# A change to a kernel

A Trainium2 kernel in raw Bass. Each change is traced through the code before it is run; then its result is given, and at the end why.

## The inputs

From the reference program:

~~~python
D_MODEL = 1024
BATCH = 1
SEQ = 512
DEPTH = 1
GLA_HEADS = 4
GLA_DK = D_MODEL // 8
GLA_DV = D_MODEL // 4
GLA_GATE_RANK = 16
GLA_TAU = 16.0
GLA_CHUNK = 64
GLA_K_WIDTH = GLA_HEADS * GLA_DK
GLA_V_WIDTH = GLA_HEADS * GLA_DV
ATT_GROUPS = ((128, 1), (512, 4), (2048, 16))
ATT_HEADS_PER_GROUP = 8
ATT_HEAD_DIM = 64
ATT_BLOCK = 128
ROT_DIM = ATT_HEAD_DIM // 4
ROPE_THETA = 500000.0
ATT_QKV_WIDTH = len(ATT_GROUPS) * ATT_HEADS_PER_GROUP * ATT_HEAD_DIM
ATT_OUT_WIDTH = ATT_HEADS_PER_GROUP * ATT_HEAD_DIM
IN_SPLIT_SIZES = (GLA_K_WIDTH, GLA_K_WIDTH, GLA_V_WIDTH, GLA_V_WIDTH, GLA_GATE_RANK,
                  ATT_QKV_WIDTH, ATT_QKV_WIDTH, ATT_QKV_WIDTH, D_MODEL, D_MODEL)
IN_WIDTH = sum(IN_SPLIT_SIZES)
N_EXPERTS = 32
TOP_K = 4
EXPERT_FF = D_MODEL
SWIGLU_LIMIT = 7.0
SWIGLU_ALPHA = 1.702
MOE_BLOCK = 128
EPS = 1e-5
kernel_name = 'hybrid_gla_dilated_attn_moe'
_drawn_inputs = setup_inputs
def setup_inputs(seed: int = 0) -> dict:
    key = jax.random.key(seed)
    ks = jax.random.split(key, 17)
    def nrm(k, shape, scale):
        return jax.random.normal(k, shape, jnp.float32) * scale
    return {
        'x': nrm(ks[0], (BATCH, SEQ, D_MODEL), 1.0),
        'norm_mix_g': 1.0 + nrm(ks[1], (DEPTH, D_MODEL), 0.02),
        'w_in': nrm(ks[2], (DEPTH, D_MODEL, IN_WIDTH), D_MODEL ** -0.5),
        'gla_gate_up': nrm(ks[3], (DEPTH, GLA_GATE_RANK, GLA_K_WIDTH), GLA_GATE_RANK ** -0.5),
        'gla_gate_bias': nrm(ks[4], (DEPTH, GLA_K_WIDTH), 0.1),
        'gla_norm_g': 1.0 + nrm(ks[5], (DEPTH, GLA_DV), 0.02),
        'w_branch_gla': nrm(ks[6], (DEPTH, GLA_V_WIDTH, D_MODEL), GLA_V_WIDTH ** -0.5),
        'w_branch_att': nrm(ks[7], (DEPTH, ATT_OUT_WIDTH, D_MODEL), ATT_OUT_WIDTH ** -0.5),
        'w_mix_out': nrm(ks[8], (DEPTH, D_MODEL, D_MODEL), D_MODEL ** -0.5),
        'norm_ffn_g': 1.0 + nrm(ks[9], (DEPTH, D_MODEL), 0.02),
        'router_w': nrm(ks[10], (DEPTH, D_MODEL, N_EXPERTS), D_MODEL ** -0.5),
        'router_b': nrm(ks[11], (DEPTH, N_EXPERTS), 0.01),
        'expert_w_gate_up': nrm(ks[12], (DEPTH, N_EXPERTS, D_MODEL, 2 * EXPERT_FF), D_MODEL ** -0.5),
        'expert_b_gate_up': nrm(ks[13], (DEPTH, N_EXPERTS, 2 * EXPERT_FF), 0.01),
        'expert_w_down': nrm(ks[14], (DEPTH, N_EXPERTS, EXPERT_FF, D_MODEL), EXPERT_FF ** -0.5),
        'expert_b_down': nrm(ks[15], (DEPTH, N_EXPERTS, D_MODEL), 0.01),
        'norm_final_g': 1.0 + nrm(ks[16], (D_MODEL,), 0.02),
    }
def setup_inputs(seed=0):
    import zlib
    import numpy as np
    out = dict(_drawn_inputs(seed))
    spreads = {}
    factors = {'expert_b_gate_up': 8.0, 'expert_b_down': 8.0, 'norm_final_g': 2.859}
    for name, (base, spread) in spreads.items():
        noise = np.random.default_rng([zlib.crc32(name.encode()), seed]).standard_normal(out[name].shape)
        drawn = base * np.exp(spread * noise) if base else spread * noise
        out[name] = jnp.asarray(drawn.astype(out[name].dtype))
    for name, factor in factors.items():
        out[name] = (out[name] * factor).astype(out[name].dtype)
    return out
~~~

## The kernel

This version passes the check below. Parts that the changes do not touch are left out, as marked.

~~~python
import math
from contextlib import ExitStack, contextmanager
import numpy as np
import concourse.bass as bass
from concourse import mybir
F32 = mybir.dt.float32
F32R = mybir.dt.float32r
I32 = mybir.dt.int32
U32 = mybir.dt.uint32
ALU = mybir.AluOpType
ACT = mybir.ActivationFunctionType
AX = mybir.AxisListType
P = 128
SEQ, D_MODEL = 512, 1024
NB = SEQ // P
KT = D_MODEL // P
HALF_KT = KT // 2
COLS = 512
# ... lines 19 to 23 left out
ATT_HEADS, HEAD_DIM, ROT_DIM, ROPE_THETA = 8, 64, 16, 500000.0
RES = 4
ATT_OUT = ATT_HEADS * HEAD_DIM
ATT_QKV = len(ATT_GROUPS) * ATT_OUT
# ... lines 28 to 35 left out
COL_AV = COL_AQ + 2 * ATT_QKV
COL_GATE = COL_AV + ATT_QKV
# ... lines 38 to 40 left out
def shape_constants():
    c = {}
    c["identity"] = np.eye(P, dtype=np.float32)
    half = ROT_DIM // 2
# ... lines 45 to 75 left out
class Chain:
    def __init__(self, engine, semaphore):
        self.engine, self.semaphore, self.at, self.n = engine, semaphore, 0, 0
    def __call__(self, instruction):
        instruction.then_inc(self.semaphore, 1)
        self.n += 1
        self.engine.wait_ge(self.semaphore, self.at + self.n)
    def enter(self, i, per_iteration):
        self.before = self.at + self.n
        self.at, self.n = self.before + i * per_iteration, 0
    def leave(self, iterations, per_iteration):
        assert self.n == per_iteration, (self.n, per_iteration)
        self.at, self.n = self.before + iterations * per_iteration, 0
class Kernel:
    def __init__(self, nc, t):
        self.nc, self.t, self.groups = nc, t, 0
    def sem(self, name):
        handle = self.nc.alloc_semaphore(name=name)
        if self.stage_sems is not None:
            self.stage_sems.append(handle)
        return handle
# ... lines 97 to 104 left out
    def sb(self, stack, name, shape, dt=F32):
        return stack.enter_context(self.nc.sbuf_tensor(name, shape, dt))
    def build(self):
        nc = self.nc
        with ExitStack() as top:
            self.stage_sems = None
            self.psum = top.enter_context(nc.psum_tensor("psum", [P, 8, COLS], F32))
            self.bank = [self.psum[:, i, :] for i in range(8)]
            self.chain_sem = {e: self.sem(f"chain_{e}") for e in ("pe", "act", "dve", "pool", "sp")}
            self.chain = {}
            self.loaded = [self.sem(f"chunk_loaded{c}") for c in range(2)]
            self.hi_done = [self.sem(f"chunk_hi_done{c}") for c in range(2)]
            self.lo_done = [self.sem(f"chunk_lo_done{c}") for c in range(2)]
            self.chunk_used = self.sem("chunk0_used")
            self.bank_full = [self.sem(f"bank_full{b}") for b in range(NB)]
            self.bank_free = [self.sem(f"bank_free{b}") for b in range(NB)]
            self.ident = self.sb(top, "identity_sb", [P, P])
            self.rank = self.sb(top, "rank_in_expert", [P, NB, N_EXPERTS])
            self.place = self.sb(top, "place_in_further", [P, NB, N_EXPERTS])
            self.block_expert = self.sb(top, "further_block_expert", [P, self.FURTHER], I32)
# ... lines 125 to 130 stand in the diff
                self.mixer(mixer)
            with ExitStack() as late:
                self.pairs = self.sb(late, "token_and_weight", [P, NB, N_EXPERTS, 4], F32R)
                self.down_bias = self.sb(late, "down_bias_hi_lo_hi", [3 * N_EXPERTS, D_MODEL], F32R)
                self.weightsT = self.sb(late, "weightsT_hi_hi_lo", [3 * N_EXPERTS, SEQ], F32R)
                with ExitStack() as further:
                    self.further_memory(further)
                with ExitStack() as moe:
# ... lines 139 to 141 left out
                    self.rowsT = [self.sb(moe, n, [P, KT, P], F32R) for n in ("rowsT_hi", "rowsT_lo")]
                    self.actT = [self.sb(moe, n, [P, KT, P], F32R) for n in ("activationsT_hi", "activationsT_lo")]
                    self.chunk_loaded = [self.sem(f"expert_chunk_loaded{j}") for j in range(self.RING)]
# ... lines 145 to 156 left out
                    self.moe = {n: self.sem("moe_" + n) for n in (
                        "tables_in", "weight_rows", "weights_turned", "hi", "lo", "slots_free", "gu", "sig", "p", "act",
# ... lines 159 to 161 left out
                    self.residual_stored, self.normed_stored = self.sem("residual_stored"), self.sem("normed_stored")
                    self.out_stored = self.sem("out_stored")
# ... lines 164 to 166 left out
                    with self.stage() as s:
                        self.experts(s)
    def link(self, name, engine):
        c = self.chain.setdefault(name, Chain(engine, self.chain_sem[name]))
# ... lines 171 to 177 stand in the diff
        with ExitStack() as s:
            self.gla(s)
# ... lines 180 to 188 stand in the diff
        self.whi = [self.sb(stack, f"chunk_hi{c}", [P, HALF_KT, COLS], F32R) for c in range(2)]
        self.wlo = [self.sb(stack, f"chunk_lo{c}", [P, HALF_KT, COLS], F32R) for c in range(2)]
    def load_group(self, sp, g, source):
        for c in range(2):
            sp.wait_ge(self.lo_done[c], g)
            sp.dma_start(self.raw[c][:], source(c)).then_inc(self.loaded[c], 16)
    def split_hi(self, act, g, c):
        act.wait_ge(self.loaded[c], g * 16 + 16)
        act.wait_ge(self.bank_full[NB - 1] if c else self.chunk_used, g)
        act.copy(self.whi[c][:], self.raw[c][:]).then_inc(self.hi_done[c], 1)
    def split_lo(self, dve, g, c):
        dve.wait_ge(self.hi_done[c], g + 1)
        dve.tensor_tensor(self.wlo[c][:], self.raw[c][:], self.whi[c][:].bitcast(F32),
                          ALU.subtract).then_inc(self.lo_done[c], 1)
    def multiply_group(self, pe, g, tokens, weights_stay=False, lhs=None, between=None, ready=None):
        for c in range(2):
            pe.wait_ge(self.lo_done[c], g + 1)
            if ready:
                ready(c)
            for b in range(NB):
                if c == 0:
                    pe.wait_ge(self.bank_free[b], g)
                last = self.multiply_block(pe, c, b, self.bank[b], tokens, weights_stay, lhs)
                if c == 1:
                    last.then_inc(self.bank_full[b], 1)
# ... lines 214 to 217 left out
    def multiply_block(self, pe, c, b, bank, tokens, weights_stay=False, lhs=None):
        x_hi, x_lo = lhs or (self.x_hi, self.x_lo)
        for kk in range(HALF_KT):
            k = HALF_KT * c + kk
            hi, lo = self.whi[c], self.wlo[c]
# ... lines 223 to 231 left out
    def w_in_chunk(self, col):
        def source(c):
            return self.t["w_in"][0, c * HALF_KT * P:(c + 1) * HALF_KT * P, bass.ds(col, COLS)].rearrange(
                "(k p) n -> p k n", p=P)
        return source
# ... lines 237 to 240 left out
    def residue(b):
        return slice(b, SEQ, RES)
    def run_groups(self, kind, engine, base, n, source=None, tokens=None, weights_stay=False, lhs=None,
                   evacuate=None, next_split=False):
        def step(i, last):
            g = base + i
            if kind == "load":
                self.load_group(engine, g, lambda c: source(i)(c))
            elif kind == "multiply":
                self.multiply_group(engine, g, tokens, weights_stay, lhs)
            else:
                split = self.split_hi if kind == "hi" else self.split_lo
                more = next_split or not last
                if more:
                    split(engine, g + 1, 0)
                if evacuate:
                    for b in range(NB):
                        engine.wait_ge(self.bank_full[b], g + 1)
                        evacuate(i, b).then_inc(self.bank_free[b], 1)
                if more:
                    split(engine, g + 1, 1)
        start, n = n if isinstance(n, tuple) else (0, n)
        if kind in ("load", "multiply"):
            with engine.Fori(start, n) as i:
                step(i, False)
        else:
            if n - start > 1:
                with engine.Fori(start, n - 1) as i:
                    step(i, False)
            step(n - 1, True)
    def gla(self, stack):
        nc, t = self.nc, self.t
        H, L = GLA_HEADS, SEQ
# ... lines 274 to 279 stand in the diff
        decay = self.sb(stack, "chunk_decays", [P, H, N_CHUNKS])
        with self.stage() as s:
            self.gla_stage(s, qk, v, sg, b_sum, mask, kd, decay)
    def gla_stage(self, stack, qk, v, sg, b_sum, mask, kdT, decay):
        nc, t = self.nc, self.t
        H, L = GLA_HEADS, SEQ
        GROUPS_QK, GROUPS_V, GROUPS_R = 2 * GLA_K_WIDTH // COLS, GLA_V_WIDTH // COLS, GLA_V_WIDTH // COLS
        base = self.groups
        base_r, base_v = base + GROUPS_QK, base + GROUPS_QK + GROUPS_R
        self.groups = base_att = base_v + GROUPS_V
        C, STEPS, LAST_UPDATE = GLA_CHUNK, 2 * NB, N_CHUNKS - 1
        z = kdT
        keep = self.sb(stack, "scan_keep_sb", [P, H * L])
        w_lr = self.sb(stack, "w_lr", [P, KT, P])
        w_lr_hi = self.sb(stack, "w_lr_hi", [P, KT, GLA_RANK], F32R)
        w_lr_lo = self.sb(stack, "w_lr_lo", [P, KT, GLA_RANK], F32R)
# ... lines 296 to 306 left out
        soft = self.yg[:, 0:H, :]
        grow, shrink = self.yg[:, 0:H, :], self.yg[:, H:2 * H, :]
        by_chunk = lambda ap: ap.rearrange("p (c n) -> p c n", n=GLA_CHUNK)
        x_in = [self.sem(f"x_in{b}") for b in range(NB)]
        ident_in, g_in, squared, mean_done, powed = (self.sem(n) for n in (
            "identity_in", "norm_mix_g_in", "x_squared", "x_mean_done", "x_powed"))
        scaled, turned, xh_done, xl_done = (self.sem(n) for n in ("x_scaled", "x_turned", "xh_done", "xl_done"))
        small_in, lr_in, mask_in = self.sem("gla_small_in"), self.sem("w_lr_in"), self.sem("gla_mask_in")
        lr_hi, lr_lo, lr_full, lr_out = (self.sem(n) for n in ("lr_hi_done", "lr_lo_done", "lr_full", "lr_out"))
        z_full, z_out, soft_done = (self.sem(n) for n in ("z_full", "z_out", "soft_done"))
        summed, to_end, grown, shrunk, end_grown, kd_done, decays_done = (self.sem("gla_" + n) for n in (
            "summed", "to_end", "grown", "shrunk", "end_grown", "kd_done", "decays_done"))
        at = self.sb(stack, "products_masked", [P, 3, 2, P])
# ... lines 320 to 327 left out
        S = {n: self.sem("gla_" + n) for n in (
# ... lines 329 to 345 left out
        with nc.Block() as block:
            @block.sync
            def _(sp):
# ... lines 349 to 359 left out
                for j in range(2):
                    sp.dma_start(mask[:, j, :], t["gla_mask"]).then_inc(mask_in, 16)
# ... lines 362 to 379 left out
            def _(pe):
# ... lines 381 to 400 left out
                def updates(d):
# ... lines 402 to 408 left out
                    for j in range(2):
                        for c in chunks(n):
                            half = slice(c % 2 * C, (c % 2 + 1) * C)
# ... lines 412 to 490 left out
            def _(act):
# ... lines 492 to 511 left out
                self.run_groups("hi", act, base, GROUPS_QK, next_split=True,
                                evacuate=lambda i, b: act.copy(qk[:, i, b, :] if isinstance(i, int) else
# ... lines 514 to 517 left out
                self.run_groups("hi", act, base_r, GROUPS_R, next_split=True,
                                evacuate=lambda i, b: act.activation(sg[:, b, bass.ds(i * COLS, COLS)],
# ... lines 520 to 571 left out
            def _(dve):
# ... lines 573 to 577 left out
                def lo(i):
# ... lines 579 to 606 left out
                def decays(h):
# ... lines 608 to 613 left out
                    dve.wait_ge(self.bank_free[h], base + 2)
                    dve.tensor_tensor(kdT[:, h, :], qk[:, 1, h, :], kdT[:, h, :], ALU.mult).then_inc(kd_done, 1)
                    dve.wait_ge(shrunk, h + 1)
                    dve.wait_ge(kd_done, h + 1)
                    dve.tensor_tensor(qk[:, 1, h, :], qk[:, 1, h, :], shrink[:, h, :], ALU.mult).then_inc(decays_done, 1)
                def gate_rows(i):
                    for b in range(NB):
                        dve.wait_ge(self.bank_free[b], base_r + i + 1)
# ... lines 622 to 630 left out
                for h in range(H):
                    b_c = by_chunk(b_sum[:, h, :])
                    dve.tensor_tensor(by_chunk(kdT[:, h, :]), b_c[:, :, GLA_CHUNK - 1:].to_broadcast([P, N_CHUNKS, GLA_CHUNK]),
                                      b_c, ALU.subtract).then_inc(to_end, 1)
# ... lines 635 to 694 left out
                        mask_products(d + 2)
                mean_squares(STEPS - 1)
                norm(STEPS - 1)
                self.split_lo(dve, base_att, 1)
# ... lines 699 to 711 stand in the diff
        self.groups = base_gate = base_v + G
# ... lines 713 to 719 stand in the diff
        neg_a = self.sb(stack, "att_negated", [P, 2, ATT_KEYS])
        neg_b = self.h[:, NB // 2:, :].rearrange("p b n -> p (b n)")
        neg = [neg_a[:, 0, :], neg_a[:, 1, :], neg_b[:, 0:ATT_KEYS], neg_b[:, ATT_KEYS:2 * ATT_KEYS]]
# ... lines 723 to 726 left out
        low = self.sb(stack, "att_minus_max", [P, BUFS])
        den = self.sb(stack, "att_sum", [P, BUFS])
        inv = self.sb(stack, "att_inverse_sum", [P, BUFS])
        S = {n: self.sem("att_" + n) for n in ("scores", "max_done", "exp_done", "inverted", "probs_done", "probs_turned",
                                               "probsT_a", "probsT_b", "pv_done", "pair_out")}
        mask_in = [self.sem(f"att_mask_in{i}") for i in range(2)]
        SCALE = HEAD_DIM ** -0.5
        scores = [self.psum[:, 4 + 2 * u:6 + 2 * u, :].rearrange("p a n -> p (a n)") for u in range(2)]
        flat = lambda ap: ap.rearrange("p a n -> p (a n)")
        half = lambda h: slice(h * HEAD_DIM, (h + 1) * HEAD_DIM)
        with nc.Block() as block:
# ... lines 738 to 743 stand in the diff
                    self.load_group(sp, base + i, lambda c: self.w_in_chunk(COL_AQ + COLS * i)(c))
# ... lines 745 to 751 stand in the diff
                    for b in range(NB):
                        pe.wait_ge(rotated, NB * i + b + 1)
                        pe.wait_ge(stored, NB * i)
                        for d in range(HALF_KT):
                            last = pe.transpose(self.bank[4 + b][:, d * P:(d + 1) * P],
                                                row[:, b, d * P:(d + 1) * P], self.ident[:])
                        last.then_inc(turned, 1)
                def score(j):
                    r, p = divmod(j, HEADS // 2)
                    by4 = slice(r, SEQ, RES)
                    if j:
# ... lines 763 to 775 stand in the diff
                    pe.wait_ge(S["probs_done"], m + 1)
                    if m:
                        pe.wait_ge(S["probsT_a"], m)
                        pe.wait_ge(S["probsT_b"], m)
                    else:
                        pe.wait_ge(self.bank_free[0], base_gate)
                        pe.wait_ge(self.bank_free[1], base_gate)
# ... lines 783 to 787 left out
                def values(j):
# ... lines 789 to 793 left out
                    else:
                        pe.wait_ge(self.bank_free[2 + j], base_gate)
                    for i in range(TILES):
                        for h in range(2):
                            cols = half(2 * p + h)
                            val = v[:, 0, i, cols] if i < NB else v[:, i - NB + 1, r, cols]
                            last = pe.matmul(self.bank[2 + j % 2][half(h), 0:P], val, pT[:, (2 * j + h) % T_BUFS, i, :],
                                             start=(i == 0), stop=(i == TILES - 1))
                    last.then_inc(S["pv_done"], 1)
                def qk_group(i, before=None):
                    self.multiply_group(pe, base + i, self.block_of, between=before)
                def gate_blocks(c, blocks):
                    pe.wait_ge(self.lo_done[c], base_gate + 1)
                    for b in blocks:
                        last = self.multiply_block(pe, c, b, self.bank[4 + b], None, weights_stay=True)
                        if c:
                            last.then_inc(self.bank_full[b], 1)
                    return last
                with pe.Fori(1, 2 * G) as i:
                    qk_group(i, lambda: turn_rows(i - 1))
                self.multiply_group(pe, base_v, self.block_of, between=lambda: turn_rows(2 * G - 1))
# ... lines 815 to 817 left out
                for j in range(PAIRS):
# ... lines 819 to 822 left out
                    if j + 2 < PAIRS:
                        score(j + 2)
                    elif j + 2 == PAIRS:
                        pe.wait_ge(S["max_done"], 2 * PAIRS)
                        gate_blocks(0, range(NB)).then_inc(self.chunk_used, 1)
                gate_blocks(1, (0, 1))
                values(PAIRS - 1)
                gate_blocks(1, (2, 3))
            @block.scalar
            def _(act):
# ... lines 833 to 842 stand in the diff
                    if m >= BUFS:
                        act.wait_ge(S["inverted"], m - BUFS + 1)
                    act.activation(neg[u], neg[u], ACT.Exp, bias=low[:, u:u + 1], scale=-1.0,
                                   accum_out=den[:, u:u + 1]).then_inc(S["exp_done"], 1)
                def probsT_a(m):
                    act.wait_ge(S["probs_turned"], 2 * m + 1)
                    if m >= T_BUFS:
                        act.wait_ge(S["pv_done"], (m - T_BUFS) // 2 + 1)
                    act.copy(flat(pT[:, m % T_BUFS, 0:NB, :]), self.bank[0]).then_inc(S["probsT_a"], 1)
                def pair_out(j):
# ... lines 853 to 858 stand in the diff
                        exps(0)
                        exps(1)
                    for b in range(NB):
                        act.wait_ge(self.bank_full[b], base_v + i + 1)
                        act.copy(v[:, i, b, :], self.bank[b]).then_inc(self.bank_free[b], 1)
                    if i + 1 < G:
                        self.split_hi(act, base_v + i + 1, 1)
                for j in range(PAIRS):
                    probsT_a(2 * j)
                    if j + 1 < PAIRS:
# ... lines 869 to 873 left out
                    if j + 2 == PAIRS:
                        self.split_hi(act, base_gate, 1)
                self.split_hi(act, base_gate + 1, 0)
                pair_out(PAIRS - 1)
# ... lines 878 to 884 stand in the diff
                        dve.wait_ge(self.bank_free[b], base + i + 1)
                        dve.wait_ge(rotated, NB * i + b)
                        dve.tensor_tensor(turn[:, 0], heads[:, :, 0:ROT_DIM], table(0, ROT_DIM), ALU.mult).then_inc(prod, 1)
                        dve.tensor_tensor(turn[:, 1, :, 0:HALF], heads[:, :, HALF:ROT_DIM], table(ROT_DIM, HALF),
                                          ALU.mult).then_inc(prod, 1)
                        dve.tensor_tensor(turn[:, 1, :, HALF:], heads[:, :, 0:HALF], table(ROT_DIM + HALF, HALF),
                                          ALU.mult).then_inc(prod, 1)
                        dve.wait_ge(prod, 3 * (NB * i + b + 1))
# ... lines 893 to 907 stand in the diff
                        dve.wait_ge(mask_in[r % 2], 16)
                    dve.wait_ge(S["scores"], m + 1)
                    if m >= BUFS:
                        dve.wait_ge(S["probs_turned"], 2 * (m - BUFS + 1))
                        dve.wait_ge(S["exp_done"], m - BUFS + 1)
                    dve.tensor_tensor_reduce(out=neg[u], in0=scores[m % 2][:, 0:ATT_KEYS], in1=mask[:, r % 2, :],
                                             scale=-SCALE, scalar=3.0e38, op0=ALU.add, op1=ALU.min,
                                             accum_out=low[:, u:u + 1]).then_inc(S["max_done"], 1)
# ... lines 916 to 928 left out
                with dve.Fori(2 * G + 1, 3 * G) as i:
                    for c in range(2):
                        self.split_lo(dve, base + i, c)
                self.split_lo(dve, base_gate, 0)
# ... lines 933 to 956 left out
    def mix_and_route(self, stack):
        nc, t = self.nc, self.t
        GATES, GLA, MIX = 2 * D_MODEL // COLS, D_MODEL // COLS, D_MODEL // COLS
        base = self.groups
# ... lines 961 to 966 left out
        S = {n: self.sem("mix_" + n) for n in ("y_hi", "y_lo", "x_in", "att_gated", "added", "merged_hi", "merged_lo",
                                               "gates_ready")}
        att_full = [self.sem(f"att_branch_full{b}") for b in range(NB)]
# ... lines 970 to 986 left out
        low = self.sb(stack, "minus_top", [P, NB])
# ... lines 988 to 993 left out
        before = self.sb(stack, "before_r", [P, P], F32R)
# ... lines 995 to 998 left out
        half = self.sb(stack, "minus_half2", [P, 1])
# ... lines 1000 to 1006 left out
        with nc.Block() as block:
# ... lines 1008 to 1061 left out
            def _(pe):
# ... lines 1063 to 1072 left out
                for c in range(2):
                    pe.wait_ge(self.lo_done[c], base_att + 1)
                    for b in range(NB):
# ... lines 1076 to 1083 left out
                        last.then_inc(self.bank_full[b] if c else att_full[b], 1)
# ... lines 1085 to 1089 left out
                self.multiply_group(pe, base_mix, self.block_of,
                                    ready=lambda c: pe.wait_ge(S["merged_lo"], HALF_KT * (c + 1)))
                def mix_block(c, b):
                    pe.wait_ge(self.lo_done[c], last_mix + 1)
                    if c == 0:
                        pe.wait_ge(self.bank_free[b], last_mix)
                    last = self.multiply_block(pe, c, b, self.bank[b], self.block_of)
                    if c:
                        last.then_inc(self.bank_full[b], 1)
                def turn(n):
                    b, f = divmod(n, 2)
                    pe.wait_ge(self.bank_free[b], base_mix + 1 + f)
# ... lines 1102 to 1106 left out
                    last.then_inc(R["turned"], 1)
# ... lines 1108 to 1157 left out
            def _(act):
                def gate_out(i, b):
                    return act.activation(gate[:, bass.ds(4 * i + b, 1), :].rearrange("p a n -> p (a n)"),
                                          self.bank[b], ACT.Sigmoid)
                for b in range(NB):
# ... lines 1163 to 1168 stand in the diff
                    act.wait_ge(self.bank_free[b], base + GATES)
                act.sem_inc(S["gates_ready"], 1)
                for g in range(base_gla, base_mix + 1):
                    self.split_hi(act, g, 0)
                    self.split_hi(act, g, 1)
                    if g > base_gla:
                        self.merged_hi(act, S, merged, g - 1 - base_gla)
                self.split_hi(act, last_mix, 0)
                self.split_hi(act, last_mix, 1)
                act.wait_ge(R["bias_in"], 7 * 16)
                act.copy(bias[:], raw_bias).then_inc(R["bias_hi"], 1)
                act.copy(down_bias[:], raw_down).then_inc(R["bias_hi"], 1)
                def square(b, i):
                    act.wait_ge(self.bank_free[b], base_mix + i + 1)
                    act.wait_ge(self.lo_done[1], last_mix + 1)
                    act.activation(hn[b][:, COLS_OF(i)], h[:, b, COLS_OF(i)], ACT.Square,
                                   accum_out=ss[:, b, i:i + 1]).then_inc(R["squared"], 1)
                def hT_out(n):
                    act.wait_ge(R["turned"], n + 1)
                    act.wait_ge(self.lo_done[0], last_mix + 1)
                    if n >= 4:
                        act.wait_ge(R["routed"], n - 3)
                    at = n % 4 % 2 * HALF_KT
                    act.copy(hT[:, n // 2 % 2, at:at + HALF_KT, :],
                             self.bank[4 + n % 2].rearrange("p (k n) -> p k n", n=P)).then_inc(R["hT_out"], 1)
                def exps(b):
                    act.wait_ge(R["low"], b + 1)
                    act.activation(ex[:, b, :], top[:, b, 0:TOP_K], ACT.Exp, bias=low[:, b:b + 1],
                                   accum_out=tot[:, b:b + 1]).then_inc(R["exps"], 1)
                    act.activation(ex_all[:, b, :], logits[:, b, :], ACT.Exp, bias=low[:, b:b + 1]).then_inc(R["exps"], 1)
# ... lines 1199 to 1215 left out
                act.wait_ge(self.bank_full[NB - 1], last_mix + 1)
# ... lines 1217 to 1221 left out
                for n, part_ in enumerate((1, 1, 2)):
                    act.copy(self.weight_rows[:, :, n, :], self.pairs[:, :, :, part_].bitcast(F32)).then_inc(E_S["weight_rows"], 1)
            @block.vector
            def _(dve):
                self.split_lo(dve, base + 1, 1)
                for n, (lo, y, hi) in enumerate(((ya_lo, self.ya, ya_hi), (yg_lo, self.yg, yg_hi))):
                    dve.wait_ge(S["y_hi"], n + 1)
                    dve.tensor_tensor(lo[:], y[:], hi[:].bitcast(F32), ALU.subtract).then_inc(S["y_lo"], 1)
# ... lines 1230 to 1234 left out
                for c in range(2):
                    for b in range(NB):
                        m = NB * c + b
                        dve.wait_ge(self.bank_full[b] if c else att_full[b], base_att + 1 if c else 1)
                        dve.tensor_tensor(merged[:, m, :], gate[:, KT + m, :], self.bank[b] if c else self.bank[4 + b],
                                          ALU.mult).then_inc(self.bank_free[b] if c else S["att_gated"], 1)
                    self.split_lo(dve, base_gla, c)
                for i in range(GLA):
                    self.split_lo(dve, base_gla + i + 1, 0)
                    for b in range(NB):
                        m = NB * i + b
                        dve.wait_ge(self.bank_full[b], base_gla + i + 1)
                        if m >= 2:
                            dve.wait_ge(S["added"], m - 1)
                        dve.tensor_tensor(part[:, m % 2], gate[:, m, :], self.bank[b], ALU.mult).then_inc(self.bank_free[b], 1)
                        dve.wait_ge(self.bank_free[b], base_gla + i + 1)
                        dve.wait_ge(S["att_gated"], NB)
                        dve.wait_ge(self.bank_free[b], base_gla)
# ... lines 1253 to 1280 left out
                    dve.tensor_scalar(low[:, b:b + 1], top[:, b, 0:1], -1.0, None, ALU.mult).then_inc(R["low"], 1)
# ... lines 1282 to 1285 left out
                def weigh(b, n):
                    at = slice(b, b + n)
# ... lines 1288 to 1295 left out
                def rank(bank, blocks):
                    n = len(blocks)
                    at = bank[:, 0:n * E].rearrange("p (b n) -> p b n", n=E)
# ... lines 1299 to 1360 left out
    CHUNKS, PER_HALF, WIDE = 12, 4, 1024
    RING, SLOTS = 8, 4
# ... lines 1363 to 1376 left out
    def hi(self, act, c, i=0):
# ... lines 1378 to 1380 left out
    def lo(self, dve, c, i=0):
        s = c % self.SLOTS
        dve.wait_ge(self.moe["hi"], self.PER_TURN * i + c + 1)
        dve.tensor_tensor(self.expert_lo[s][:], self.expert_ring[c % self.RING][:], self.expert_hi[s][:].bitcast(F32), ALU.subtract).then_inc(self.moe["lo"], 1)
# ... lines 1385 to 1410 left out
    def gather(self, pool, e, u, first=False):
# ... lines 1412 to 1435 left out
    def experts(self, stack):
        nc, t = self.nc, self.t
        E, W, GU, BODY, TURN, SLOTS, RING = N_EXPERTS, self.WIDE, self.GU, self.PER_BODY, self.PER_TURN, self.SLOTS, self.RING
# ... lines 1439 to 1444 left out
        hi, lo, list_hot, list_rows, list_index, pick_bias, gather = (
# ... lines 1446 to 1452 left out
        half = self.sb(stack, "minus_half3", [P, 1])
        S = self.moe
# ... lines 1455 to 1461 left out
        def scatter(pool, e, u, first=False):
# ... lines 1463 to 1487 left out
        def turned_lo(dve, e, hi_done, done, hi_t, dst):
            for f in range(2):
                at = slice(HALF_KT * f, HALF_KT * (f + 1))
# ... lines 1491 to 1493 left out
        def gate_up_bias(pe, u):
            for m, bank in enumerate(h_banks):
                at = slice(m % 2 * 2 * E, (m % 2 + 1) * 2 * E)
# ... lines 1497 to 1549 left out
        def gate_sigmoid(act, e, first=False):
# ... lines 1551 to 1554 left out
        def rows_out(act, e0, i, u):
            e = i * self.UNROLL + e0
            for m in range(2):
                act.wait_ge(S["slots_free"], TURN * i + self.body_chunk(e0, BODY - 1) + 1 + SLOTS)
                if e0:
                    act.wait_ge(S["scattered"], 16 * e)
                act.activation(y[:, m * COLS:(m + 1) * COLS], y_banks[m], ACT.Copy,
                               scale=weight[u][:, 0:1]).then_inc(S["y_out"], 1)
# ... lines 1563 to 1574 left out
        def swiglu_in(dve, e, c, i, first=False):
# ... lines 1576 to 1586 left out
        def swiglu_out(dve, e, first=False):
# ... lines 1588 to 1638 left out
        PEELED, LAST = 2, E - 1
# ... lines 1640 to 1648 left out
        with nc.Block() as block:
            @block.sync
            def _(sp):
# ... lines 1652 to 1677 left out
                for m in range(2):
                    at = slice(m * COLS, (m + 1) * COLS)
# ... lines 1680 to 1704 left out
            def _(act):
# ... lines 1706 to 1712 left out
                first = self.body_chunk(LAST, 0)
# ... lines 1714 to 1732 left out
            def _(dve):
# ... lines 1734 to 1748 left out
                first = self.body_chunk(LAST, 0)
# ... lines 1750 to 1754 left out
                for m, bank in enumerate(last_banks):
                    at = slice(m * COLS, (m + 1) * COLS)
# ... lines 1757 to 1778 left out
            def _(pe):
# ... lines 1780 to 1796 left out
                first = self.body_chunk(LAST, 0)
# ... lines 1798 to 1819 left out
    def further_memory(self, stack):
        E, W, RING = N_EXPERTS, self.WIDE, 4
        F = self.further = {}
# ... lines 1823 to 1841 left out
        F["half"] = self.sb(stack, "minus_half4", [P, 1])
    def further_blocks(self):
        nc, t = self.nc, self.t
        E, N, W, RING = N_EXPERTS, self.CHUNKS, self.WIDE, 4
        wgu, wd = t["expert_w_gate_up"][0], t["expert_w_down"][0]
        F = self.further
        ring, bias, rows, xT, gv, uv, sg, a, aT, y, hot = (F[n] for n in (
            "ring", "bias", "rows", "xT", "gv", "uv", "sg", "a", "aT", "y", "hot"))
        slot_no, starts, one, pick, place, none, index, weight, squares, ss, rs, half = (F[n] for n in (
            "slot_no", "starts", "one", "pick", "place", "none", "index", "weight", "squares", "ss", "rs", "half"))
        S = {n: self.sem("further_" + n) for n in (
            "in", "cleared", "place", "hot", "listed", "none", "index", "gathered", "x_turned", "xT", "picked", "used",
            "h_full", "split", "sig", "p", "act", "a_turned", "aT", "y_full", "y_out", "scattered", "passed", "half_set",
            "total_out", "squared", "means", "powed", "done")}
        total, total_in = self.total_sb, self.sem("further_total_in")
        loaded = [self.sem(f"further_loaded{j}") for j in range(RING)]
        flat = lambda ap: ap.rearrange("p k n -> p (k n)")
        def when_any(engine, body, first=None, then=None):
# ... lines 1860 to 1871 left out
        def further_sp(sp):
# ... lines 1873 to 1880 left out
            def body(i):
                e = expert_of(sp, i)
                for j in range(N):
                    half, k = divmod(j, self.PER_HALF)
# ... lines 1885 to 1897 left out
        def further_pool(pool):
            last_row = pool.to_reg(SEQ - 1)
            def first():
# ... lines 1901 to 1942 left out
        def further_dve(dve):
            def body(i):
# ... lines 1945 to 1959 left out
                for n in range(4):
                    both = self.bank[n].rearrange("p (n a) -> p n a", a=2)
                    at = slice(n * W // 4, (n + 1) * W // 4)
                    dve.tensor_scalar(gv[:, at], both[:, :, 0], SWIGLU_LIMIT, None, ALU.min).then_inc(S["split"], 1)
# ... lines 1964 to 1980 left out
        def further_pe(pe):
# ... lines 1982 to 1988 left out
            def body(i):
# ... lines 1990 to 2001 left out
                for j in range(N):
                    half, k = divmod(j, self.PER_HALF)
# ... lines 2004 to 2042 left out
~~~

## The check

Each version is built for the chip and then run in the instruction-level simulator with its race detector on. The run must end, and the outputs must be finite and agree with the reference within bounds. A version can fail by a data race, a semaphore race, a deadlock, NaN or inf, wrong values, a read of memory that it has not written, or a refusal by the build. The simulator fills memory that was never written with NaN and refuses most reads of bytes that still belong to an earlier tile.

## Change 1, to the kernel above

~~~diff
--- before.py
+++ after.py
@@ -125,6 +125,8 @@
             self.n_further = self.sb(top, "further_blocks", [P, 1], I32)
             self.normed = nc.dram_tensor("normed_rows", [SEQ, D_MODEL], F32).ap()
             self.total = nc.dram_tensor("residual_rows", [SEQ, D_MODEL], F32).ap()
+            self.yg_away = nc.dram_tensor("y_glaT_away", [P, KT * SEQ], F32).ap()
+            self.yg_stored, self.yg_back = self.sem("y_gla_stored"), self.sem("y_gla_back")
             self.h = self.sb(top, "h_sb", [P, NB, D_MODEL])
             self.counts = self.sb(top, "tokens_of_expert", [P, N_EXPERTS])
             with ExitStack() as mixer:
@@ -171,7 +173,7 @@
         c.engine = engine
         return c
     def mixer(self, stack):
-        self.yg = self.sb(stack, "y_glaT", [P, KT, SEQ])
+        self.low = self.sb(stack, "att_window0_low_then_y_att_split", [P, KT, SEQ], F32R)
         self.x_hi = self.sb(stack, "xT_hi", [P, KT, SEQ], F32R)
         self.x_lo = self.sb(stack, "xT_lo", [P, KT, SEQ], F32R)
         self.ring(stack)
@@ -180,9 +182,10 @@
         self.ya = self.h[:, 0:NB // 2, :].rearrange("p b n -> p (b n)").rearrange("p (k n) -> p k n", n=SEQ)
         with ExitStack() as s:
             self.attention(s)
+        self.yg = self.sb(stack, "y_glaT_back", [P, KT, SEQ])
         self.gate = self.sb(stack, "gatesT", [P, 2 * KT, SEQ])
         self.yg_split = [self.sb(stack, "y_glaT_" + n, [P, KT, SEQ], F32R) for n in ("hi", "lo")]
-        self.ya_split = [self.sb(stack, "y_attT_" + n, [P, HALF_KT, SEQ], F32R) for n in ("hi", "lo")]
+        self.ya_split = [self.low[:, at:at + HALF_KT, :] for at in (0, HALF_KT)]
         self.gated = self.sb(stack, "gated_gla", [P, 2, SEQ])
     def ring(self, stack):
         self.raw = [self.sb(stack, f"chunk{c}", [P, HALF_KT, COLS]) for c in range(2)]
@@ -274,6 +277,7 @@
         qk = self.sb(stack, "gla_qkT", [P, 2, H, L])
         v = self.sb(stack, "gla_v", [P, NB, GLA_V_WIDTH])
         sg = self.sb(stack, "gla_silu_r", [P, NB, GLA_V_WIDTH])
+        self.yg = self.h[:].rearrange("p b n -> p (b n)").rearrange("p (k n) -> p k n", n=SEQ)
         b_sum = self.sb(stack, "decay_sums", [P, H, L])
         mask = self.sb(stack, "gla_mask_twice", [P, 2, P])
         kd = self.sb(stack, "decay_z_then_k_to_chunk_endT", [P, H, L])
@@ -699,13 +703,15 @@
                 self.split_lo(dve, base_att + 1, 0)
     def attention(self, stack):
         G = len(ATT_GROUPS)
-        q = self.sb(stack, "att_qT", [P, G * HALF_KT, SEQ])
-        k = self.sb(stack, "att_kT", [P, G * HALF_KT, SEQ])
+        q = self.sb(stack, "att_qT", [P, (G - 1) * HALF_KT, SEQ])
+        k = self.sb(stack, "att_kT", [P, (G - 1) * HALF_KT, SEQ])
+        near = [[self.sb(stack, f"att_{x}T_window0_hi", [P, HALF_KT, SEQ], F32R), self.low[:, at:at + HALF_KT, :]]
+                for x, at in (("q", 0), ("k", HALF_KT))]
         v = self.sb(stack, "att_v", [P, G, NB, ATT_OUT])
         mask = self.sb(stack, "att_mask_sb", [P, 2, ATT_KEYS])
         with self.stage() as s:
-            self.attention_stage(s, q, k, v, mask)
-    def attention_stage(self, stack, q, k, v, mask):
+            self.attention_stage(s, q, k, near, v, mask)
+    def attention_stage(self, stack, q, k, near, v, mask):
         nc, t = self.nc, self.t
         G, HALF = len(ATT_GROUPS), ROT_DIM // 2
         base, base_v = self.groups, self.groups + 2 * G
@@ -713,7 +719,8 @@
         rope = self.sb(stack, "rope_sb", [P, NB, 2 * ROT_DIM])
         rope_in, rotated, turned, stored, masks_in = (self.sem("att_" + n) for n in (
             "rope_in", "rotated", "turned", "stored", "masks_in"))
-        prod = self.sem("att_rope_products")
+        prod, near_hi = self.sem("att_rope_products"), self.sem("att_window0_hi")
+        (q_hi, q_lo), (k_hi, k_lo) = near
         HEADS, TILES = ATT_HEADS, ATT_KEYS // P
         PAIRS = RES * HEADS // 2
         BUFS, T_BUFS = 4, 3
@@ -738,6 +745,7 @@
             @block.sync
             def _(sp):
                 sp.dma_start(rope[:], t["rope"].rearrange("(b p) n -> p b n", p=P)).then_inc(rope_in, 16)
+                sp.dma_start(self.yg_away, self.yg[:].rearrange("p k n -> p (k n)")).then_inc(self.yg_stored, 16)
                 for r in range(2):
                     sp.dma_start(mask[:, r, :], t["att_mask"][r]).then_inc(masks_in, 16)
                 with sp.Fori(2, 3 * G + 1) as i:
@@ -745,7 +753,12 @@
                 for r in range(2, RES):
                     sp.wait_ge(S["max_done"], HEADS * (r - 1))
                     sp.dma_start(mask[:, r % 2, :], t["att_mask"][r]).then_inc(mask_in[r % 2], 16)
-                self.load_group(sp, base_gate + 1, self.w_in_chunk(COL_GATE + COLS))
+                for c in range(2):
+                    sp.wait_ge(self.lo_done[c], base_gate + 1)
+                    sp.dma_start(self.raw[c][:], self.w_in_chunk(COL_GATE + COLS)(c)).then_inc(self.loaded[c], 16)
+                    if c == 0:
+                        sp.wait_ge(S["max_done"], 2 * PAIRS)
+                        sp.dma_start(q[:].rearrange("p k n -> p (k n)"), self.yg_away).then_inc(self.yg_back, 16)
             @block.tensor
             def _(pe):
                 def turn_rows(i):
@@ -763,13 +776,14 @@
                         pe.wait_ge(S["max_done"], 2 * j)
                     else:
                         pe.wait_ge(stored, NB * 2 * G)
-                    for h in range(2):
-                        pe.matmul(scores[h][:, 0:SEQ], q[half(h), p, by4], k[half(h), p, :], start=True, stop=True)
+                    for n, (qs, ks) in enumerate(((q_hi, k_hi), (q_hi, k_lo), (q_lo, k_hi))):
+                        for h in range(2):
+                            pe.matmul(scores[h][:, 0:SEQ], qs[half(h), p, by4], ks[half(h), p, :], start=(n == 0), stop=(n == 2))
                     for g in (1, 2):
                         at = SEQ + (g - 1) * P
                         for h in range(2):
-                            last = pe.matmul(scores[h][:, at:at + P], q[half(h), g * HALF_KT + p, by4],
-                                             k[half(h), g * HALF_KT + p, by4], start=True, stop=True)
+                            last = pe.matmul(scores[h][:, at:at + P], q[half(h), (g - 1) * HALF_KT + p, by4],
+                                             k[half(h), (g - 1) * HALF_KT + p, by4], start=True, stop=True)
                             if g == 2:
                                 last.then_inc(S["scores"], 1)
                 def turn_probs(m):
@@ -833,10 +847,28 @@
                 def rows_out(i, b):
                     act.wait_ge(turned, NB * i)
                     return act.copy(row[:, b, :], self.bank[b])
+                def near_out(i, hi):
+                    for b in range(NB):
+                        act.wait_ge(turned, NB * i + b + 1)
+                        act.copy(hi[:, :, b * P:(b + 1) * P],
+                                 self.bank[4 + b].rearrange("p (d n) -> p d n", n=P)).then_inc(near_hi, 1)
                 for b in range(NB):
                     act.copy(row[:, b, :], self.bank[b]).then_inc(self.bank_free[b], 1)
                 self.split_hi(act, base + 1, 1)
-                self.run_groups("hi", act, base, (1, 2 * G), next_split=True, evacuate=rows_out)
+                self.split_hi(act, base + 2, 0)
+                near_out(0, q_hi)
+                for b in range(NB):
+                    act.wait_ge(self.bank_full[b], base + 2)
+                    rows_out(1, b).then_inc(self.bank_free[b], 1)
+                self.split_hi(act, base + 2, 1)
+                self.run_groups("hi", act, base, (2, G + 1), next_split=True, evacuate=rows_out)
+                self.split_hi(act, base + G + 2, 0)
+                near_out(G, k_hi)
+                for b in range(NB):
+                    act.wait_ge(self.bank_full[b], base + G + 2)
+                    rows_out(G + 1, b).then_inc(self.bank_free[b], 1)
+                self.split_hi(act, base + G + 2, 1)
+                self.run_groups("hi", act, base, (G + 2, 2 * G), next_split=True, evacuate=rows_out)
                 def exps(m):
                     u = m % BUFS
                     act.wait_ge(S["max_done"], m + 1)
@@ -853,6 +885,7 @@
                     r, p = divmod(j, HEADS // 2)
                     act.wait_ge(S["pv_done"], j + 1)
                     act.copy(self.ya[:, p, r:SEQ:RES], self.bank[2 + j % 2][:, 0:P]).then_inc(S["pair_out"], 1)
+                act.wait_ge(self.yg_stored, 16)
                 for i in range(G):
                     self.split_hi(act, base_v + i + 1, 0)
                     if i + 1 == G:
@@ -878,7 +911,7 @@
             @block.vector
             def _(dve):
                 dve.wait_ge(rope_in, 16)
-                def rotate(i, qk, at):
+                def rotate(i, qk, at, split=None):
                     for b in range(NB):
                         heads = row[:, b, :].rearrange("p (h n) -> p h n", n=HEAD_DIM)
                         table = lambda a, n: rope[:, b, a:a + n].unsqueeze(1).to_broadcast([P, ATT_HEADS, n])
@@ -893,15 +926,25 @@
                         dve.tensor_tensor(heads[:, :, 0:ROT_DIM], turn[:, 0], turn[:, 1], ALU.add).then_inc(rotated, 1)
                     for b in range(NB):
                         dve.wait_ge(turned, NB * i + b + 1)
+                        if split:
+                            hi, lo = split
+                            dve.wait_ge(near_hi, NB * (i // G) + b + 1)
+                            dve.tensor_tensor(lo[:, :, b * P:(b + 1) * P], self.bank[4 + b].rearrange("p (d n) -> p d n", n=P),
+                                              hi[:, :, b * P:(b + 1) * P].bitcast(F32), ALU.subtract).then_inc(stored, 1)
+                            continue
                         dve.tensor_copy(qk[:, bass.ds(at * HALF_KT, HALF_KT), b * P:(b + 1) * P],
                                         self.bank[4 + b].rearrange("p (d n) -> p d n", n=P)).then_inc(stored, 1)
                 self.split_lo(dve, base + 1, 1)
-                rotate(0, q, 0)
-                for first, start, qk in ((0, 1, q), (G, 0, k)):
-                    with dve.Fori(start, G) as i:
+                rotate(0, q, None, near[0])
+                for first, qk in ((0, q), (G, k)):
+                    if first:
+                        for c in range(2):
+                            self.split_lo(dve, base + first + 1, c)
+                        rotate(first, k, None, near[1])
+                    with dve.Fori(1, G) as i:
                         for c in range(2):
                             self.split_lo(dve, base + first + i + 1, c)
-                        rotate(first + i, qk, i)
+                        rotate(first + i, qk, i - 1)
                 def mask_and_max(m):
                     r, u = m // HEADS, m % BUFS
                     if m % HEADS == 0 and r >= 2:
@@ -1163,6 +1206,7 @@
                     act.activation(gate[:, b, :], self.bank[4 + b], ACT.Sigmoid).then_inc(self.bank_free[b], 1)
                 self.split_hi(act, base + 1, 1)
                 act.copy(ya_hi[:], self.ya[:]).then_inc(S["y_hi"], 1)
+                act.wait_ge(self.yg_back, 16)
                 act.copy(yg_hi[:], self.yg[:]).then_inc(S["y_hi"], 1)
                 self.run_groups("hi", act, base, (1, GATES), next_split=True, evacuate=gate_out)
                 for b in range(NB):
~~~

### Trace

1. The hunks in order.
- build: adds DRAM tensor `yg_away` [128, 4096] and semaphores `yg_stored`, `yg_back`.
- mixer: `y_glaT` is replaced by `self.low` [128, 8, 512] F32R.
- mixer, after attention: `self.yg` becomes the new tensor `y_glaT_back`; `ya_split` becomes the two halves of `self.low`.
- gla: `self.yg` becomes a view of all of `self.h`.
- attention: `q`, `k` shrink from 12 to 8 tiles; `near` adds two F32R hi tensors [128, 4, 512] with lo halves in `self.low`.
- attention_stage: semaphore `near_hi`; unpacks `near`.
- SP: stores `self.yg` to `yg_away`; later loads `yg_away` into `q` on `yg_back`.
- PE `score`: window 0 in three F32R passes; windows 1, 2 index `(g - 1) * HALF_KT + p`.
- ACT: `near_out` copies banks 4 to 7; groups 1 and 4 peeled; waits `yg_stored`.
- DVE: `rotate` gains `split`; group 3 peeled.
- mix ACT: waits `yg_back` before reading `self.yg`.

2. PE counts, G = 3. `qk_group(i)` for i = 1..5 runs `turn_rows(i - 1)`, and the group at `base_v` runs `turn_rows(5)`. `turn_rows(i)` waits `rotated` ≥ 4i+b+1 and `stored` ≥ 4i, then raises `turned`. The place of `between` is in left-out lines 214 to 217; the printed loop leaves only the end of a chunk for it.

3. ACT order against these. After `split_hi(base+2, 0)`, which needs `chunk_used` ≥ base+2 (chunk 0 of group 1), `near_out(0)` waits `turned` ≥ 1..4. That needs `rotated` 1..4, which DVE gives in `rotate(0)` after `split_lo(base+1, 1)`; ACT issued `split_hi(base+1, 1)` earlier. No cycle. `run_groups(..., (2, 4))` runs i = 2 in the loop and step 3 outside, splitting base+3 and base+4. The peeled part splits base+5 and evacuates group 4 at `bank_full` ≥ base+5. `(5, 6)` runs step 5 alone and splits base+6. Every group 1..5 is evacuated once and every split base+2..base+6 is issued once.

4. `near_out(3, k_hi)` waits `turned` ≥ 13..16, from `turn_rows(3)` in group 4. That needs `lo_done` ≥ base+5 and `rotated` ≥ 13..16. DVE's peeled code does `split_lo(base+4, c)` and then `rotate(3)`; `split_hi(base+4, 1)` was issued in step 3 of `run_groups`, ahead of `near_out`. `split_hi(base+5, 0)` needs the load of group 5, which waits `lo_done[0]` ≥ base+5, given by that same peeled split. The chain resolves.

5. DVE indices. q: `rotate(0)` split, then i = 1, 2 give `rotate(1, q, 0)`, `rotate(2, q, 1)` with splits base+2, base+3. k: split base+4, `rotate(3)` split, then `rotate(4, k, 0)`, `rotate(5, k, 1)` with splits base+5, base+6. Tiles 0..3 and 4..7 lie inside the 8-tile tensors and match PE's `(g - 1) * HALF_KT + p`. `stored` still rises 4 per call, 24 in all, matching `pe.wait_ge(stored, NB * 2 * G)`.

6. Do ACT and DVE meet on bank 4+b? The Trainium skill, PSUM — Partial Sum Buffer, states that even two readers of one bank and quadrant collide. `dve.wait_ge(near_hi, NB * (i // G) + b + 1)` gives 1..4 for i = 0 and 5..8 for i = 3, and only ACT raises it, on the copy itself. DVE therefore reads after ACT finished. The next transposes wait `stored` ≥ 4(i+1), behind both readers. The subtraction has one PSUM input, the hi input is bitcast, and ACT writes an F32R SBUF output from PSUM.

7. Accumulation in `score`. `scores[0]` is banks 4 and 5, `scores[1]` banks 6 and 7. Columns 0:512 fill bank 4 or 6 alone, so the two interleaved groups have separate banks, each with `start` at n = 0 only. The g = 1, 2 matmuls at columns 512 and 640 fall in banks 5 and 7. The heads are different row tiles writing different banks. Both operands of the new matmuls are F32R; whether the builder accepts a stride-4 F32R stationary of 64 partitions, the Trainium skill does not say.

8. The alias of `self.yg` on `self.h`. The store reads `self.h` at the start of the attention stage, after the GLA stage closed; `stage` is left out. ACT's writers of `self.h` (`exps` on `neg_b`, `pair_out` on `ya`) follow `act.wait_ge(self.yg_stored, 16)`. DVE writes `neg[2]` in `mask_and_max(2)` without that wait. It passes `dve.wait_ge(S["scores"], 3)`, and PE issues `score` behind the V groups; `multiply_group` for `base_v + 1` waits `bank_free` ≥ base_v+1, which ACT raises after the wait. The exact place of the first `mask_and_max` calls lies in left-out lines 933 onward, so this stays open. Uses of `self.h` inside GLA and the buffer behind `row` are also left out.

9. `self.low` reuse. Its last attention readers are the score matmuls; as `ya_split` it is written in the mix stage by `act.copy(ya_hi[:], self.ya[:])` and the DVE subtraction, both fully covering their halves before use. A stage boundary lies between.

10. The load back. `sp.dma_start(q[:]..., self.yg_away)` waits `max_done` ≥ 32, the last of 2·16 increments, so all score matmuls reading `q` have finished. The DRAM write is ordered before it through `yg_stored`, ACT's `bank_free` increments, PE and DVE. Sizes agree: 8·512 = 4096 values per partition. The destination, however, is `att_qT`.

11. Who writes `y_glaT_back` before it is read? It is allocated by `self.yg = self.sb(stack, "y_glaT_back", ...)` after attention's stack closes. It is the first allocation after that release and has the 16 KiB size of `q`, the first allocation of attention, so the change relies on a shared address. No printed instruction writes under the name `y_glaT_back` before it is read. The first access is `act.copy(yg_hi[:], self.yg[:])`, followed by DVE's `tensor_tensor(lo[:], y[:], ...)`. `act.wait_ge(self.yg_back, 16)` orders the copy after the DMA, but the bytes were last written as `att_qT`. If the addresses coincide, they belong to an earlier tensor and the simulator refuses the read; if they differ, the read meets unwritten or other stale bytes. The passing code writes `yg` under the one name it reads.

12. Space. Attention trades 16 KiB of `q`, `k` for 16 KiB of hi tensors, and `low` takes the place of `y_glaT`. The mix stage gains 16 KiB for `y_glaT_back` and drops 16 KiB of `ya_split`. No growth.

13. Weighing. Counts, banks and indices of steps 2 to 7 close on printed lines. The DVE write of `neg[2]` against the store is at most a possible race, probably ordered through ACT and PE. The read of `y_glaT_back` in step 11 occurs on every schedule and has no earlier writer under that name. The forecast is a refused read of another tensor's bytes at `act.copy(yg_hi[:], self.yg[:])` in the mix stage.

Verdict before the run: it reads memory that it has not written, or goes out of bounds (chance of passing: 10 in 100).

### Result

The version read memory that it had not written, or went out of bounds.

~~~text
RuntimeError: Attempt to read data for sbuf tensor y_glaT_back (id: 55) accessed memory that's potentially conflicting with
  - att_qT (line 106, 
~~~

## Why change 1 failed

Another version passed the same check. Against the failing version:

~~~diff
--- before.py
+++ after.py
@@ -179,10 +179,11 @@
         self.ring(stack)
         with ExitStack() as s:
             self.gla(s)
+        self.back = self.sb(stack, "att_qT_then_y_glaT", [P, KT, SEQ])
         self.ya = self.h[:, 0:NB // 2, :].rearrange("p b n -> p (b n)").rearrange("p (k n) -> p k n", n=SEQ)
         with ExitStack() as s:
             self.attention(s)
-        self.yg = self.sb(stack, "y_glaT_back", [P, KT, SEQ])
+        self.yg = self.back
         self.gate = self.sb(stack, "gatesT", [P, 2 * KT, SEQ])
         self.yg_split = [self.sb(stack, "y_glaT_" + n, [P, KT, SEQ], F32R) for n in ("hi", "lo")]
         self.ya_split = [self.low[:, at:at + HALF_KT, :] for at in (0, HALF_KT)]
@@ -703,7 +704,7 @@
                 self.split_lo(dve, base_att + 1, 0)
     def attention(self, stack):
         G = len(ATT_GROUPS)
-        q = self.sb(stack, "att_qT", [P, (G - 1) * HALF_KT, SEQ])
+        q = self.back
         k = self.sb(stack, "att_kT", [P, (G - 1) * HALF_KT, SEQ])
         near = [[self.sb(stack, f"att_{x}T_window0_hi", [P, HALF_KT, SEQ], F32R), self.low[:, at:at + HALF_KT, :]]
                 for x, at in (("q", 0), ("k", HALF_KT))]
~~~

The message is the simulator's refusal of a read of bytes that belong to an earlier tensor. The change sends the GLA result back with `sp.dma_start(q[:].rearrange("p k n -> p (k n)"), self.yg_away)`, so the 8·512 = 4096 values per partition are written under the name `att_qT`. After attention's stack closes, `self.yg = self.sb(stack, "y_glaT_back", [P, KT, SEQ])` makes a new tensor that no printed instruction writes before it is read. Its first read, likely `act.copy(yg_hi[:], self.yg[:])`, is timed correctly by `act.wait_ge(self.yg_back, 16)`, but the bytes were last written as `att_qT`, which the message names. The rule comes from the checker and its message, not from a skill page.

The repair allocates `self.back` once on the mixer's stack, ahead of attention, and sets `q = self.back` and `self.yg = self.back`. Writer and reader then share one tensor. This is a cure: it also removes the reliance on the allocator placing the two tensors at one address.

Both tensors hold 16 KiB per partition, and the message shows that they overlap. If they coincide exactly, which is likely but not printed, a chip would read the right data after the wait and only the checker objects; not run.

The trace in hindsight. Step 11 decided it: no writer under `y_glaT_back` before it is read, bytes last written as `att_qT`. Of its two branches, the message supports the overlap with `att_qT`; exact coincidence is not shown. Step 7's doubt about the stride-4 F32R stationary is settled for the build and the simulator, since the passing version keeps the same matmuls; on the chip it is not run. Step 8's possible race of DVE's `neg[2]` write against the store of `self.h` stands unchanged in the passing version, where the race detector did not report it; on the chip it is not run. Steps 2, 3, 4, 8 and 9 rested on left-out lines: the place of `between` and `chunk_used`, the `mask_and_max` calls, and `stage`.

To carry over. When a change parks data in SBUF across a stage boundary by writing into one tensor and reading from another allocated later, check that the write and the first read use the same tensor handle and that no other tensor is written over its bytes between them; a semaphore wait orders the read but does not pass the bytes to the new name.
